# Decoder block: two gated FFNs, causal attention, convolution, adaptive layer norms

A Trainium2 kernel in Tile, and a series of changes to it. Each change is traced through the code, then its result is given.

The kernel carries 512 tokens through a first FFN, an attention branch merged with a 31-tap convolution branch, and a second FFN, each with adaptive modulation and layer norm. Weights are split into F32R high and low parts, so a dense product becomes three matmuls into a PSUM bank, and `load_added` builds the low part with a ScalarE negation and an accumulating DMA. Attention runs as 64 units whose loop interleaves a queue of projection tasks, fetched in a window of `AHEAD` tasks, with convolution taps on VectorE. Tags with fixed `bufs` (`raw` 3, `whi` and `wlo` 5, `g` 4) bound what is live, and Tile adds the semaphores. An instruction given to `tc.keep_in_program_order` is kept behind the other work traced last on its engine when the call is made, while other ready work may move.

## The inputs

The reference program's inputs, by name, type and shape:

~~~text
x: float32 [1, 512, 1024]
c: float32 [1, 1024]
w_ada: float32 [1, 1024, 9216]
b_ada: float32 [1, 9216]
ffn1_w_gu: float32 [1, 1024, 5632]
ffn1_w_down: float32 [1, 2816, 1024]
ln1_g: float32 [1, 1024]
ln1_b: float32 [1, 1024]
w_in: float32 [1, 1024, 7168]
w_sb_out: float32 [1, 1024, 1024]
conv_w: float32 [1, 31, 1024]
conv_b: float32 [1, 1024]
conv_ln_g: float32 [1, 1024]
conv_ln_b: float32 [1, 1024]
w_conv_out: float32 [1, 1024, 1024]
w_out: float32 [1, 1024, 1024]
ln2_g: float32 [1, 1024]
ln2_b: float32 [1, 1024]
ffn2_w_gu: float32 [1, 1024, 5632]
ffn2_w_down: float32 [1, 2816, 1024]
ln3_g: float32 [1, 1024]
ln3_b: float32 [1, 1024]
~~~

## The kernel

This version passes the check below.

~~~python
from contextlib import ExitStack
import concourse.bass as bass
import concourse.tile as tile
from concourse import mybir
from concourse._compat import with_exitstack
F32 = mybir.dt.float32
F32R = mybir.dt.float32r
BF16 = mybir.dt.bfloat16
AF = mybir.ActivationFunctionType
ALU = mybir.AluOpType
PSUM = bass.MemoryType.PSUM
P = 128
S = 512
D = 1024
KC = D // P
NT = S // P
FF = 2816
NF = FF // P
NH = 16
DH = 64
CW = 31
NFIRST = 8
SEG = 2
RES = 4
LATE_AT = (0, 1)
FIRST_DVE = (1, 3)
PIECES = ((0, 512), (512, 1024))
LAG = 2
ADA = 3
TH = 3
AHEAD = 3
CONV_PACE = 2.4
NH_BUF = 4
ALPHA = 2.0 ** 0.25
EPS = 1e-5
QSCALE = 0.125
@with_exitstack
def decoder_block(ctx: ExitStack, tc: tile.TileContext, a: dict, out: bass.AP):
    nc = tc.nc
    core = ctx.enter_context(tc.tile_pool(name="core", bufs=1))
    wts = ctx.enter_context(tc.tile_pool(name="wts", bufs=1))
    banks = {}
    def open_pool(name, side="left", space=None):
        kw = {"space": space} if space is not None else {"side": side}
        cm = tc.tile_pool(name=name, bufs=1, reuse_waits="tile", **kw)
        return cm, cm.__enter__()
    def close_pool(cm):
        cm.__exit__(None, None, None)
    def open_banks(name, **bufs):
        if banks:
            close_pool(banks["cm"])
        banks["cm"], banks["pool"] = open_pool(name, space=PSUM)
        banks["bufs"] = bufs
    def bank(name, tag="ps"):
        return banks["pool"].tile([P, 512], F32, tag=tag, name=name, bufs=banks["bufs"][tag])
    open_banks("psum1", ps=8)
    cvec = core.tile([P, KC], F32, name="cvec")
    vec = core.tile([P, 13 * KC], F32, name="vec")
    sc = core.tile([P, KC], F32, name="silu_c")
    ones = core.tile([P, P], F32, tag="uf", name="ones", bufs=2)
    nc.gpsimd.memset(ones, 1.0)
    ident = core.tile([P, P], F32, name="ident")
    nc.gpsimd.affine_select(ident, ones, [[-1, P]], ALU.is_equal, 0.0, base=0, channel_multiplier=1)
    ones_r = core.tile([P, P], F32R, name="ones_r")
    nc.vector.tensor_copy(ones_r, ones)
    own_token = core.tile([P, S], BF16, name="own_token")
    nc.gpsimd.memset(own_token[:, 0 : S - P], 0.0)
    nc.gpsimd.affine_select(own_token[:, S - P : S], ones, [[1, P]], ALU.is_equal, 0.0, base=0, channel_multiplier=-1)
    mhalf = core.tile([P, 1], F32, name="mhalf")
    nc.gpsimd.memset(mhalf, -0.5)
    b0pair = vec[:, 0:16].rearrange("p (c two) -> p c two", two=2)
    ln_gT = {1: vec[:, 16:24], 2: vec[:, 32:40]}
    ln_bT = {1: vec[:, 24:32], 2: vec[:, 40:48]}
    cv_b = vec[:, 48:56]
    cln_g = vec[:, 56:64]
    cln_b = vec[:, 64:72]
    ada_bT = vec[:, 72:104]
    cv_w = core.tile([P, KC, CW], F32, name="cv_w")
    issued = {}
    def load(dst, src, chain=False):
        ins = nc.sync.dma_start(dst, src).ins
        if "last" in issued:
            tc.add_manual_dep(ins, issued["last"].name,
                              mybir.DependencyInfo(mybir.DependencyClass.NoSync, mybir.DependencyReason.DATA),
                              reason="first loads in order of use")
        if chain:
            issued["last"] = ins
    def split_w(raw, lo_eng):
        hi = wts.tile([P, 1024], F32R, align_bytes=256, tag="whi", name="whi", bufs=5)
        lo = wts.tile([P, 1024], F32R, align_bytes=256, tag="wlo", name="wlo", bufs=5)
        nc.scalar.copy(hi, raw)
        lo_eng.tensor_sub(lo, raw, hi.bitcast(F32))
        return hi, lo
    def raw_tile(src, chain=False):
        raw = wts.tile([P, 1024], F32, tag="raw", name="raw", bufs=3)
        load(raw, src, chain)
        return raw
    def load_w(src, lo_eng=None):
        return split_w(raw_tile(src), lo_eng or nc.gpsimd)
    in_turn = {"on": False}
    def load_added(src):
        raw = raw_tile(src)
        hi = wts.tile([P, 1024], F32R, align_bytes=256, tag="whi", name="whi", bufs=5)
        lo = wts.tile([P, 1024], F32R, align_bytes=256, tag="wlo", name="wlo", bufs=5)
        for make in (lambda: nc.scalar.copy(hi, raw), lambda: nc.scalar.mul(lo, hi.bitcast(F32), -1.0)):
            ins = make()
            if in_turn["on"]:
                tc.keep_in_program_order(ins)
        nc.gpsimd.dma_start(out=lo, in_=src, accum_op=ALU.add)
        return hi, lo
    def load_gated(src, G):
        raw = raw_tile(src)
        nc.gpsimd.tensor_mul(raw, raw, G)
        return split_w(raw, nc.vector)
    def dense(ps, w, u, c0=0, c1=S, k0=0, k1=KC):
        (wh, wl), (uh, ul) = w, u
        for k in range(k0, k1):
            ks = slice(k * P, (k + 1) * P)
            nc.tensor.matmul(ps[:, c0:c1], wh[:, ks], mov(uh, k)[:, c0:c1], start=(k == 0), stop=False)
            nc.tensor.matmul(ps[:, c0:c1], wh[:, ks], mov(ul, k)[:, c0:c1], start=False, stop=False)
            nc.tensor.matmul(ps[:, c0:c1], wl[:, ks], mov(uh, k)[:, c0:c1], start=False, stop=(k == KC - 1))
    def mov(u, k):
        return u[k] if isinstance(u, list) else u[:, k, :]
    def new_u():
        uh = core.tile([P, KC, S], F32R, align_bytes=256, tag="uh", name="uh")
        ul = core.tile([P, KC, S], F32R, align_bytes=256, tag="ul", name="ul")
        return uh, ul
    background = []
    fetches = []
    def bg(n):
        for _ in range(min(n, len(background))):
            background.pop(0)()
    def prefetch(n):
        for _ in range(min(n, len(fetches))):
            fetches.pop(0)()
    def ada_ring(pool, n=ADA):
        def fetch(src):
            got = {}
            def issue():
                got["raw"] = pool.tile([P, D], F32, tag="ada", name="ada", bufs=n)
                load(got["raw"], src)
            fetches.append(issue)
            return got
        return fetch
    mods = {}
    def column_sums(parts, raw, crow):
        w = D // SEG
        for q in range(parts.shape[-1]):
            qs = slice(q * w, (q + 1) * w)
            nc.vector.scalar_tensor_tensor(raw[:, qs], raw[:, qs], 1.0, crow[:, qs], ALU.mult, ALU.mult,
                                           accum_out=parts[:, q : q + 1])
    def ada_columns(pool, ring, m, idx, crow):
        v = core.tile([P, KC], F32, name=f"mod_{m}")
        state = {}
        rows = [ring(a["ada_t"][idx, c]) for c in range(KC)]
        def step(c):
            if c == 0:
                state["parts"] = pool.tile([P, KC, SEG], F32, tag="parts", name="parts", bufs=2)
            column_sums(state["parts"][:, c, :], rows[c]["raw"], crow)
            if c == KC - 1:
                nc.vector.tensor_reduce(v, state["parts"], mybir.AxisListType.X, ALU.add)
                nc.vector.tensor_add(v, v, ada_bT[:, idx * KC : (idx + 1) * KC])
                mods[m] = v
        for c in range(KC):
            background.append(lambda c=c: step(c))
    def ada_row(pool, ring, home, m, idx, factor):
        g = home.tile([P, D], F32, name=f"mod_{m}")
        state = {}
        rows = [ring(a["ada_w"][idx, k]) for k in range(KC)]
        def step(k):
            raw = rows[k]["raw"]
            if k == 0:
                load(g, a["ada_b"][idx : idx + 1, :].broadcast_to([P, D]))
                state["acc"] = pool.tile([P, D], F32, tag="r", name="acc", bufs=2)
                nc.vector.tensor_scalar_mul(state["acc"], raw, sc[:, 0:1])
            else:
                acc = state["acc"]
                nc.vector.scalar_tensor_tensor(acc, raw, sc[:, k : k + 1], acc, ALU.mult, ALU.add)
        def end():
            acc = state["acc"]
            ah = pool.tile([P, D], F32R, tag="r", name="ah", bufs=2)
            nc.scalar.copy(ah, acc)
            for h in range(2):
                hs = slice(h * 512, (h + 1) * 512)
                al = core.tile([P, 512], F32R, tag="uf", name="al", bufs=2)
                nc.vector.tensor_sub(al, acc[:, hs], ah[:, hs].bitcast(F32))
                ps = bank(f"ps_{m}_{h}")
                nc.tensor.matmul(ps, ones_r, ah[:, hs], start=True, stop=False)
                nc.tensor.matmul(ps, ones_r, al, start=False, stop=True)
                nc.vector.tensor_add(g[:, hs], g[:, hs], ps)
            if factor != 1.0:
                nc.scalar.mul(g, g, factor)
            mods[m] = g
        for k in range(KC):
            background.append(lambda k=k: step(k))
        background.append(end)
        fetches.append(lambda: None)
    def affine_vectors(which, msc, msh):
        A = core.tile([P, KC], F32, name=f"A{which}")
        B = core.tile([P, KC], F32, name=f"B{which}")
        nc.vector.scalar_tensor_tensor(A, mods[msc], 1.0, ln_gT[which], ALU.add, ALU.mult)
        nc.vector.scalar_tensor_tensor(B, mods[msc], 1.0, ln_bT[which], ALU.add, ALU.mult)
        nc.vector.tensor_add(B, B, mods[msh])
        return A, B
    x_t = {}
    def residual_stats(pool, t, banks_t):
        r = pool.tile([P, D], F32, tag="r", name="r", bufs=2)
        st = pool.tile([P, 2, 6], F32, tag="st", name="st", bufs=2)
        for i, (c0, c1) in enumerate(PIECES):
            h, cs = c0 // 512, slice(c0, c1)
            nc.vector.tensor_add(r[:, cs], banks_t[h][:, c0 - h * 512 : c1 - h * 512], x_t[t][:, cs])
            nc.vector.bn_stats(st[:, i, :], r[:, cs])
        mv = pool.tile([P, 2], F32, tag="mv", name="mv", bufs=2)
        nc.vector.bn_aggr(mv, st)
        ve = pool.tile([P, 1], F32, tag="ve", name="ve", bufs=2)
        nc.vector.tensor_scalar_add(ve, mv[:, 1:2], EPS)
        rstd = pool.tile([P, 1], F32, tag="rstd", name="rstd", bufs=2)
        nc.gpsimd.tensor_tensor(rstd, ve, mhalf, ALU.pow)
        return r, mv, rstd
    def normalize(pool, t, banks_t):
        r, mv, rstd = residual_stats(pool, t, banks_t)
        n = core.tile([P, D], F32, tag=f"x{t}", name=f"n{t}")
        nc.vector.tensor_scalar(n, r, mv[:, 0:1], rstd, ALU.subtract, ALU.mult)
        x_t[t] = n
    def modulate(t, A, B, u):
        n = x_t[t]
        uh, ul = u
        ts_ = slice(t * P, (t + 1) * P)
        for h in range(2):
            ps = bank("ps_tr", "z" if t < NT - 1 else ("pw", "po")[h]) if "z" in banks["bufs"] else bank("ps_tr")
            for c in range(4):
                cc = 4 * h + c
                nc.tensor.transpose(ps[:, c * P : (c + 1) * P], n[:, cc * P : (cc + 1) * P], ident)
            uf = core.tile([P, 4, P], F32, tag="uf", name="uf", bufs=2)
            for c in range(4):
                cc = 4 * h + c
                nc.scalar.activation(uf[:, c, :], ps[:, c * P : (c + 1) * P], AF.Identity,
                                     bias=B[:, cc : cc + 1], scale=A[:, cc : cc + 1])
            dst = uh[:, 4 * h : 4 * h + 4, ts_]
            nc.scalar.copy(dst, uf)
            nc.vector.tensor_sub(ul[:, 4 * h : 4 * h + 4, ts_], uf, dst.bitcast(F32))
    late = []
    def layer_norm_to_u(pool, t, banks_t, A, B, u):
        normalize(pool, t, banks_t)
        late.append(lambda: modulate(t, A, B, u))
        if 1 <= t <= 2:
            late.pop(0)()
    def finish_x(which, home=None):
        row = {}
        def fetch(v):
            src = a[f"ln{which}_{v}"].broadcast_to([P, D])
            if home is None:
                row[v] = raw_tile(src)
            else:
                row[v] = home["rows"].tile([P, D], F32, tag="lnrow", name="lnrow")
                load(row[v], src)
            nc.scalar.mul(row[v], row[v], ALPHA)
        def apply(t, v):
            if t == 0:
                fetch(v)
            op = nc.gpsimd.tensor_mul if v == "g" else nc.gpsimd.tensor_add
            tc.keep_in_program_order(op(x_t[t], x_t[t], row[v]))
        return [lambda t=t, v=v: apply(t, v) for v in "gb" for t in range(NT)]
    def ln_rows(pool, which):
        rows = []
        for v in "gb":
            row = pool.tile([P, D], F32, tag="ln" + v, name="ln" + v)
            load(row, a[f"ln{which}_{v}"].broadcast_to([P, D]))
            rows.append(row)
        return rows
    def layer_norm_out(pool, t, banks_t, rows):
        r, mv, rstd = residual_stats(pool, t, banks_t)
        o = core.tile([P, D], F32, tag=f"x{t}", name="o")
        g, b = rows
        dve_from = {0: 512, 1: 512, 2: 512}.get(t, 0)
        if dve_from:
            cs = slice(D - dve_from, D)
            shift = pool.tile([P, 1], F32, tag="shift", name="shift", bufs=2)
            nc.vector.scalar_tensor_tensor(shift, mv[:, 0:1], -1.0, rstd, ALU.mult, ALU.mult)
            nc.scalar.activation(o[:, cs], r[:, cs], AF.Identity, bias=shift, scale=rstd)
            nc.gpsimd.tensor_mul(o[:, cs], o[:, cs], g[:, cs])
            nc.gpsimd.tensor_add(o[:, cs], o[:, cs], b[:, cs])
            nc.sync.dma_start(out[t * P : (t + 1) * P, cs], o[:, cs])
        for c0 in range(0, D - dve_from, 512):
            cs = slice(c0, c0 + 512)
            nc.vector.scalar_tensor_tensor(o[:, cs], r[:, cs], mv[:, 0:1], g[:, cs], ALU.subtract, ALU.mult)
            nc.vector.scalar_tensor_tensor(o[:, cs], o[:, cs], rstd, b[:, cs], ALU.mult, ALU.add)
            nc.sync.dma_start(out[t * P : (t + 1) * P, cs], o[:, cs])
    def down(nk, part, w_src, G, tok_done):
        acc = [[bank(f"y{t}{h}") for h in range(2)] for t in range(NT)]
        def products(k, t, w, s, pieces):
            (wh, wl), (sh, sl) = w, s
            tsl = slice(t * P, (t + 1) * P)
            for i, (st, wt) in enumerate(((sh, wh), (sh, wl), (sl, wh))):
                for c0, c1 in pieces:
                    h = c0 // 512
                    nc.tensor.matmul(acc[t][h][:, c0 - h * 512 : c1 - h * 512], st[:, tsl], wt[:, c0:c1],
                                     start=(k == 0 and i == 0 and c0 % 512 == 0),
                                     stop=(k == nk - 1 and i == 2 and c1 % 512 == 0))
        for k in range(nk - RES):
            n = 1 + (k % 4 == 0)
            prefetch(n)
            w = load_gated(w_src(k), G)
            s = part(k)
            for t in range(NT):
                products(k, t, w, s, PIECES)
            bg(n)
        last = [(k, load_gated(w_src(k), G), part(k)) for k in range(nk - RES, nk)]
        for t in range(NT):
            for piece in PIECES:
                for k, w, s in last:
                    products(k, t, w, s, (piece,))
            tok_done(t, acc[t])
    def dense_group(names, srcs, u, first, tags=None):
        ws = [load_w(s, nc.vector if first and i in FIRST_DVE else None) for i, s in enumerate(srcs)]
        pss = [bank(n, tag) for n, tag in zip(names, tags or ["ps"] * len(names))]
        if first:
            for c in range(2):
                for i, (ps, w) in enumerate(zip(pss, ws)):
                    dense(ps, w, u, c * 256, c * 256 + 256)
                    if c == 0 and i in LATE_AT and late:
                        late.pop(0)()
        else:
            for ps, w in zip(pss, ws):
                dense(ps, w, u)
        return pss
    def ffn(which, u, wgu, wdn, gate, first_done, tok_done):
        with tc.tile_pool(name=f"ffn{which}", bufs=1, reuse_waits="tile") as fp:
            sF = [None] * NF
            def gated(j, pa, pg):
                s = fp.tile([P, S], F32, tag="sF", name=f"sF{j}", bufs=NF)
                nc.scalar.activation(s, pa, AF.Silu)
                nc.vector.tensor_mul(s, s, pg)
                sF[j] = s
            j = first_done(gated, fp)
            while j < NF:
                first = which == 2 and j < 2
                n = 1 + j % 2 if which == 1 else 1
                prefetch(n)
                pairs = [j, j + 1] if first else [j]
                names = [f"h{i}{x}" for i in pairs for x in "ag"]
                srcs = [a[wgu][i, x] for i in pairs for x in range(2)]
                pss = dense_group(names, srcs, u, first)
                for q, i in enumerate(pairs):
                    gated(i, pss[2 * q], pss[2 * q + 1])
                j += len(pairs)
                bg(n)
                if which == 1 and j > NF - 2 * NT and j % 2:
                    load_x(j // 2 - (NF // 2 - NT))
            def part(f):
                sh = fp.tile([P, S], F32R, align_bytes=256, tag="sh", name="sh", bufs=RES + 1)
                sl = fp.tile([P, S], F32R, align_bytes=256, tag="sl", name="sl", bufs=RES + 1)
                nc.scalar.copy(sh, sF[f])
                nc.vector.tensor_sub(sl, sF[f], sh.bitcast(F32))
                return sh, sl
            down(NF, part, lambda f: a[wdn][f], mods[gate], tok_done)
    u1 = new_u()
    ln1_cm, lnp = open_pool("ln1")
    crow = lnp.tile([P, D], F32, name="crow")
    nc.sync.dma_start(crow, a["c"].broadcast_to([P, D]))
    nc.gpsimd.dma_start(vec[:, 0 : 2 * KC], a["vecs"][:, 0 : 2 * KC])
    nc.scalar.activation(crow, crow, AF.Silu)
    b1 = core.tile([P, KC, 2], F32, name="b1")
    def first_group(gated, fp):
        pss = [bank(f"first{i}") for i in range(NFIRST)]
        uh, ul = u1
        def ordered(ins):
            tc.keep_in_program_order(ins)
        for k in range(KC):
            parts = fp.tile([P, 2, SEG], F32, tag="parts0", name="parts0", bufs=2)
            xc = fp.tile([P, S], F32, tag="sF", name="xT", bufs=NF)
            load(xc, a["xT"][k], True)
            raw = None if k == 0 else raw_tile(a["gu1_first"][k], True)
            rts = []
            for x in range(2):
                for h in range(2):
                    rt = fp.tile([P, S], F32, tag="sF", name="ada0", bufs=NF)
                    load(rt, a["ada0"][k, x, :, h * 512 : (h + 1) * 512], True)
                    rts.append(rt)
            if k == 0:
                raw = raw_tile(a["gu1_first"][k], True)
            wh = wts.tile([P, 1024], F32R, align_bytes=256, tag="whi", name="whi", bufs=5)
            wl = wts.tile([P, 1024], F32R, align_bytes=256, tag="wlo", name="wlo", bufs=5)
            if k:
                ordered(nc.scalar.copy(wh, raw))
            for x in range(2):
                for h in range(2):
                    rt = rts[2 * x + h]
                    ordered(nc.vector.scalar_tensor_tensor(rt, rt, 1.0, crow[:, h * 512 : (h + 1) * 512], ALU.mult,
                                                           ALU.mult, accum_out=parts[:, x, h : h + 1]))
            m = fp.tile([P, 2], F32, tag="m0", name="m0", bufs=2)
            ordered(nc.vector.tensor_reduce(m, parts, mybir.AxisListType.X, ALU.add))
            if k == 0:
                ordered(nc.vector.tensor_scalar_add(b1[:, :, 0:1], b0pair[:, :, 0:1], 1.0))
                ordered(nc.vector.tensor_copy(b1[:, :, 1:2], b0pair[:, :, 1:2]))
            ordered(nc.vector.tensor_add(m, m, b1[:, k, :]))
            uf = fp.tile([P, S], F32, tag="sF", name="uf0", bufs=NF)
            if k == 0:
                ordered(nc.vector.tensor_scalar(uf, xc, m[:, 0:1], m[:, 1:2], ALU.mult, ALU.add))
                ordered(nc.scalar.copy(wh, raw))
            else:
                ordered(nc.scalar.activation(uf, xc, AF.Identity, bias=m[:, 1:2], scale=m[:, 0:1]))
                ordered(nc.vector.tensor_sub(wl, raw, wh.bitcast(F32)))
            ordered(nc.vector.tensor_copy(uh[:, k, :], uf))
            ordered(nc.vector.tensor_sub(ul[:, k, :], uf, uh[:, k, :].bitcast(F32)))
            if k == 0:
                ordered(nc.vector.tensor_sub(wl, raw, wh.bitcast(F32)))
            for i, ps in enumerate(pss):
                cs = slice(i * P, (i + 1) * P)
                nc.tensor.matmul(ps, wh[:, cs], uh[:, k, :], start=(k == 0), stop=False)
                nc.tensor.matmul(ps, wh[:, cs], ul[:, k, :], start=False, stop=False)
            for i, ps in enumerate(pss):
                cs = slice(i * P, (i + 1) * P)
                nc.tensor.matmul(ps, wl[:, cs], uh[:, k, :], start=False, stop=(k == KC - 1))
        load(cvec, a["cT"])
        load(vec[:, 2 * KC :], a["vecs"][:, 2 * KC :])
        load(cv_w, a["conv_w"])
        nc.scalar.activation(sc, cvec, AF.Silu)
        for q in range(NFIRST // 2):
            gated(q, pss[2 * q], pss[2 * q + 1])
        ring = ada_ring(lnp)
        ada_row(lnp, ring, lnp, "g1", 0, 0.5)
        ada_row(lnp, ring, core, "g2", 1, 1.0)
        ada_columns(lnp, ring, "sh2", 0, crow)
        ada_columns(lnp, ring, "sc2", 1, crow)
        ada_columns(lnp, ring, "sh3", 2, crow)
        ada_columns(lnp, ring, "sc3", 3, crow)
        return NFIRST // 2
    state = {}
    def tok_done1(t, banks_t):
        if t == 0:
            state["ab"] = affine_vectors(1, "sc2", "sh2")
            state["u"] = new_u()
        layer_norm_to_u(lnp, t, banks_t, *state["ab"], state["u"])
    def load_x(t):
        xt = core.tile([P, D], F32, tag=f"x{t}", name=f"x{t}")
        load(xt, a["x"][t])
        nc.scalar.mul(xt, xt, ALPHA)
        x_t[t] = xt
    def begin1(gated, fp):
        return first_group(gated, fp)
    ffn(1, u1, "gu1", "dn1", "g1", begin1, tok_done1)
    close_pool(ln1_cm)
    u2 = state["u"]
    homes = {}
    slow = finish_x(1, homes)
    open_banks("psum2", ps=3, z=2, pw=2, po=1)
    cv_cm, cvp = open_pool("mixconv", "right")
    g_cm, gp = open_pool("mixgate", "right")
    y_cm, yp = open_pool("mixy", "right")
    at_cm, ap_ = open_pool("mixa", "left")
    ysb = []
    cacc = []
    gates = {}
    qk = {}
    vq = {}
    def conv_tasks(j, h, acc):
        accs = [acc, core.tile([P, S], F32, tag="uf", name="cacc2", bufs=2)]
        def tap(i):
            o = accs[i % 2]
            hv = h[:, i : i + S]
            if i == 0:
                ins = nc.vector.tensor_scalar(o, hv, cv_w[:, j, 0:1], cv_b[:, j : j + 1], ALU.mult, ALU.add)
            elif i == 1:
                ins = nc.vector.tensor_scalar_mul(o, hv, cv_w[:, j, 1:2])
            else:
                ins = nc.vector.scalar_tensor_tensor(o, hv, cv_w[:, j, i : i + 1], o, ALU.mult, ALU.add)
            tc.keep_in_program_order(ins)
        for i in range(CW):
            background.append(lambda i=i: tap(i))
        background.append(lambda: nc.vector.tensor_add(acc, acc, accs[1]))
    def parts_of(ps, name, bufs):
        hi = ap_.tile([P, S], F32R, tag=name + "h", name=name + "h", bufs=bufs)
        lo = ap_.tile([P, S], F32R, tag=name + "l", name=name + "l", bufs=bufs)
        nc.scalar.copy(hi, ps)
        nc.vector.tensor_sub(lo, ps, hi.bitcast(F32))
        return hi, lo
    def half_dense(st, name, ks, done):
        if ks == 0:
            st["ps"] = bank(name)
        dense(st["ps"], st["w"], u2, 0, S, ks * 4, ks * 4 + 4)
        if ks == 1:
            done(st["ps"])
    def tile_tasks(src, name, done):
        st = {}
        return [(lambda: st.update(w=load_added(src)), lambda: half_dense(st, name, 0, done)),
                (None, lambda: half_dense(st, name, 1, done))]
    def set_qk(j, x, ps):
        qk[j, x] = parts_of(ps, x, 2)
    def qk_tasks(j):
        out_ = []
        for x, col in (("q", 0), ("k", 8)):
            out_ += tile_tasks(a["w_in"][col + j], x, lambda ps, x=x: set_qk(j, x, ps))
        return out_
    def glu_done(j, pa, pb):
        h = gp.tile([P, CW - 1 + S], F32, tag="g", name="h", bufs=NH_BUF)
        nc.gpsimd.memset(h[:, 0 : CW - 1], 0.0)
        nc.scalar.activation(h[:, CW - 1 :], pb, AF.Sigmoid)
        nc.vector.tensor_mul(h[:, CW - 1 :], h[:, CW - 1 :], pa)
        acc = cvp.tile([P, S], F32, tag="cacc", name=f"cacc{j}", bufs=KC)
        cacc.append(acc)
        conv_tasks(j, h, acc)
    def glu_tasks(j):
        st = {}
        return (tile_tasks(a["w_in"][24 + j], "glua", lambda ps: st.update(a=ps))
                + tile_tasks(a["w_in"][32 + j], "glub", lambda ps: glu_done(j, st["a"], ps)))
    def gate_done(name, j, ps):
        g = homes[name].tile([P, S], F32, tag=name, name=f"{name}{j}", bufs=KC)
        nc.scalar.activation(g, ps, AF.Sigmoid)
        gates[name, j] = g
    def gate_tasks(name, j):
        col = {"ga": 40, "gb": 48}[name]
        return tile_tasks(a["w_in"][col + j], name, lambda ps: gate_done(name, j, ps))
    def v_tasks(q):
        st = {}
        def block(t):
            if t == 0:
                st["h"] = ap_.tile([P, NT, 256], F32R, tag="vh", name="vh", bufs=2)
                st["l"] = ap_.tile([P, NT, 256], F32R, tag="vl", name="vl", bufs=2)
                vq[q] = (st["h"], st["l"])
            if t % 2 == 0:
                st["ps"] = bank("psv")
            ps = st["ps"]
            o = ps[:, (t % 2) * 256 : (t % 2) * 256 + 256]
            tsl = slice(t * P, (t + 1) * P)
            for k in range(KC):
                wh, wl = st["w"][k // 4]
                cs = slice((k % 4) * 256, (k % 4) * 256 + 256)
                nc.tensor.matmul(o, u2[0][:, k, tsl], wh[:, cs], start=(k == 0), stop=False)
                nc.tensor.matmul(o, u2[0][:, k, tsl], wl[:, cs], start=False, stop=False)
                nc.tensor.matmul(o, u2[1][:, k, tsl], wh[:, cs], start=False, stop=(k == KC - 1))
            if t % 2 == 1:
                dst = st["h"][:, t - 1 : t + 1, :]
                pv = ps.rearrange("p (t e) -> p t e", t=2)
                nc.scalar.copy(dst, pv)
                nc.vector.tensor_sub(st["l"][:, t - 1 : t + 1, :], pv, dst.bitcast(F32))
        def fetch():
            st["w"] = [load_added(a["w_v"][q, h]) for h in range(2)]
        return [(fetch if t == 0 else None, lambda t=t: block(t)) for t in range(NT)]
    past = [ap_.tile([P, (tb + 1) * P], F32, name=f"nb{tb}") for tb in range(NT)]
    weights = [ap_.tile([P, (tb + 1) * P], F32, name=f"be{tb}") for tb in range(NT)]
    for tb in range(NT):
        nc.gpsimd.memset(weights[tb][:, (tb + 1) * P - 1 :], 0.0)
    unit = {}
    def att_scores(i):
        j, hh, tb = i // 8, (i // 4) % 2, i % 4
        (qh, ql), (kh, kl) = qk[j, "q"], qk[j, "k"]
        rs = slice(hh * DH, (hh + 1) * DH)
        n = (tb + 1) * P
        tsl = slice(tb * P, (tb + 1) * P)
        z = bank("z", "z")
        nc.tensor.matmul(z[:, :n], qh[rs, tsl], kh[rs, :n], start=True, stop=False)
        nc.tensor.matmul(z[:, :n], qh[rs, tsl], kl[rs, :n], start=False, stop=False)
        nc.tensor.matmul(z[:, :n], ql[rs, tsl], kh[rs, :n], start=False, stop=True)
        nb = past[tb]
        be = weights[tb]
        nc.scalar.activation(nb[:, :n], z[:, :n], AF.Sigmoid, scale=-QSCALE)
        nc.scalar.activation(be[:, : n - 1], z[:, : n - 1], AF.Sigmoid, scale=QSCALE)
        nc.vector.tensor_tensor_scan(
            nb[:, 1:n][:, ::-1], nb[:, 1:n][:, ::-1],
            own_token[:, S - n + 1 : S][:, ::-1], 0.0, ALU.mult, ALU.max)
        nc.gpsimd.tensor_mul(be[:, 0 : n - 1], be[:, 0 : n - 1], nb[:, 1:n])
        unit[i] = be
    def att_transpose(i):
        tb = i % 4
        n = (tb + 1) * P
        be = unit[i]
        pw = bank("pw", "pw")
        for sb in range(tb + 1):
            ss = slice(sb * P, (sb + 1) * P)
            nc.tensor.transpose(pw[:, ss], be[:, ss], ident)
        wh = ap_.tile([P, S], F32R, tag="wTh", name="wTh", bufs=2)
        wl = ap_.tile([P, S], F32R, tag="wTl", name="wTl", bufs=2)
        nc.scalar.copy(wh[:, :n], pw[:, :n])
        nc.vector.tensor_sub(wl[:, :n], pw[:, :n], wh[:, :n].bitcast(F32))
        unit[i] = (wh, wl)
    heads = {}
    def att_values(i):
        j, hh, tb = i // 8, (i // 4) % 2, i % 4
        vh, vl = vq[j // 2]
        wh, wl = unit.pop(i)
        rs = slice(hh * DH, (hh + 1) * DH)
        vs = slice((j % 2) * P + hh * DH, (j % 2) * P + (hh + 1) * DH)
        tsl = slice(tb * P, (tb + 1) * P)
        if tb == 0:
            heads["po"] = bank("po", "po")
            if hh == 0:
                ysb.append(yp.tile([P, S], F32, tag="yF", name=f"yF{j}", bufs=KC))
        po = heads["po"]
        for sb in range(tb + 1):
            ss = slice(sb * P, (sb + 1) * P)
            nc.tensor.matmul(po[0:DH, tsl], vh[:, sb, vs], wh[:, ss], start=(sb == 0), stop=False)
            nc.tensor.matmul(po[0:DH, tsl], vh[:, sb, vs], wl[:, ss], start=False, stop=False)
            nc.tensor.matmul(po[0:DH, tsl], vl[:, sb, vs], wh[:, ss], start=False, stop=(sb == tb))
        if tb == NT - 1:
            nc.scalar.copy(ysb[j][rs, :], po[0:DH, :])
    def run(tasks):
        for pre, products in tasks:
            if pre:
                pre()
            products()
    in_turn["on"] = True
    pq, pk, pa, pb = dense_group(["q", "k", "glua", "glub"], [a["w_in"][c] for c in (0, 8, 24, 32)], u2, True,
                                 ["ps", "ps", "ps", "pw"])
    set_qk(0, "q", pq)
    set_qk(0, "k", pk)
    glu_done(0, pa, pb)
    run(v_tasks(0))
    units = 8 * KC
    urgent, other = [], []
    for j in range(1, KC):
        urgent += [(8 * j - 2, f) for f in qk_tasks(j)]
        if j % 2 == 1 and j < 7:
            urgent += [(8 * j + 8, f) for f in v_tasks(j // 2 + 1)]
        other += glu_tasks(j)
    total = len(urgent) + len(other)
    pace = total / (units + LAG + 1)
    tasks, need = [], []
    nu = no = 0
    while nu + no < total:
        slack = min([(d + 1) * pace - len(tasks) - (x + 1 - nu) for x, (d, _) in enumerate(urgent) if x >= nu],
                    default=0)
        if nu < len(urgent) and (no == len(other) or slack < TH):
            tasks.append(urgent[nu][1])
            need.append(urgent[nu][0] // 8 + (1 if urgent[nu][0] % 8 else 0))
            nu += 1
        else:
            tasks.append(other[no])
            need.append(KC)
            no += 1
    done = fetched = 0
    def advance(to):
        nonlocal done, fetched
        while done < to:
            while fetched < min(done + AHEAD, len(tasks)):
                if tasks[fetched][0]:
                    tasks[fetched][0]()
                fetched += 1
            tasks[done][1]()
            done += 1
    for i in range(units + LAG + 1):
        if i < units:
            advance(max([done] + [x + 1 for x in range(done, len(tasks)) if need[x] <= i // 8]))
            att_scores(i)
        advance((i + 1) * len(tasks) // (units + LAG + 1))
        if i > LAG:
            att_values(i - LAG - 1)
        if LAG <= i < units + LAG:
            att_transpose(i - LAG)
        bg(int((i + 1) * CONV_PACE) - int(i * CONV_PACE))
    in_turn["on"] = False
    close_pool(at_cm)
    t_cm, mp = open_pool("mixt", "left")
    b_cm, bp = open_pool("mixb", "left")
    tF = []
    homes.update(ga=mp, rows=bp)
    def parts_t(srcs):
        hs, ls = [], []
        for j, src in enumerate(srcs):
            h_ = bp.tile([P, S], F32R, align_bytes=256, tag="ph", name=f"ph{j}", bufs=KC)
            l_ = bp.tile([P, S], F32R, align_bytes=256, tag="pl", name=f"pl{j}", bufs=KC)
            nc.scalar.copy(h_, src)
            nc.vector.tensor_sub(l_, src, h_.bitcast(F32))
            hs.append(h_)
            ls.append(l_)
        return hs, ls
    yp2 = parts_t(ysb)
    close_pool(y_cm)
    n_cm, homes["gb"] = open_pool("mixgb", "right")
    open_banks("psum3", ps=8)
    normed = {}
    def conv_normalize(t):
        tsl = slice(t * P, (t + 1) * P)
        st = bp.tile([P, 2, 6], F32, tag="cst", name="cst", bufs=2)
        n = [gp.tile([P, S], F32, tag="g", name="cn", bufs=NH_BUF) for _ in range(2)]
        pts = []
        for h in range(2):
            pt = bank("pt")
            for c in range(4):
                nc.tensor.transpose(pt[:, c * P : (c + 1) * P], cacc[4 * h + c][:, tsl], ident)
            nc.vector.bn_stats(st[:, h, :], pt)
            pts.append(pt)
        mv = bp.tile([P, 2], F32, tag="cmv", name="cmv", bufs=2)
        nc.vector.bn_aggr(mv, st)
        ve = bp.tile([P, 1], F32, tag="cve", name="cve", bufs=2)
        nc.vector.tensor_scalar_add(ve, mv[:, 1:2], EPS)
        rstd = bp.tile([P, 1], F32, tag="crs", name="crs", bufs=2)
        nc.gpsimd.tensor_tensor(rstd, ve, mhalf, ALU.pow)
        for h in range(2):
            nc.vector.tensor_scalar(n[h], pts[h], mv[:, 0:1], rstd, ALU.subtract, ALU.mult)
        normed[t] = n
    def conv_swish(t):
        tsl = slice(t * P, (t + 1) * P)
        n = normed[t]
        for h in range(2):
            pb = bank("ptb")
            for c in range(4):
                cc = 4 * h + c
                nc.tensor.transpose(pb[:, c * P : (c + 1) * P], n[h][:, c * P : (c + 1) * P], ident)
            for c in range(4):
                cc = 4 * h + c
                nc.scalar.activation(cacc[cc][:, tsl], pb[:, c * P : (c + 1) * P], AF.Silu,
                                     bias=cln_b[:, cc : cc + 1], scale=cln_g[:, cc : cc + 1])
    def sb_done(j, ps):
        t = gates["ga", j]
        nc.vector.tensor_mul(t, t, ps)
        tF.append(t)
    def merge_done(j, ps):
        g = gates["gb", j]
        nc.vector.tensor_mul(g, g, ps)
        nc.vector.tensor_add(tF[j], tF[j], g)
    def proj_tasks(name, w, u, j, done):
        st = {}
        def half(ks):
            if ks == 0:
                st["ps"] = bank(name)
            dense(st["ps"], st["w"], u, 0, S, ks * 4, ks * 4 + 4)
            if ks == 1:
                done(j, st["ps"])
        return [(lambda: st.update(w=load_added(w[j])), lambda: half(0)), (None, lambda: half(1))]
    def sb(j):
        return proj_tasks("ysb", a["w_sb"], yp2, j, sb_done)
    first_part = []
    for j in range(KC):
        first_part += gate_tasks("ga", j) + sb(j)
    for j in range(KC // 2):
        first_part += gate_tasks("gb", j)
    queue = first_part + [t for j in range(KC // 2, KC) for t in gate_tasks("gb", j)]
    def advance_b(n):
        nonlocal done, fetched
        for _ in range(n):
            while fetched < min(done + AHEAD, len(queue)):
                if queue[fetched][0]:
                    queue[fetched][0]()
                fetched += 1
            queue[done][1]()
            done += 1
    done = fetched = 0
    taps = len(background)
    n1 = len(first_part) - 2
    for i in range(len(first_part)):
        advance_b(1)
        bg(min(n1, i + 1) * taps // n1 - min(n1, i) * taps // n1)
        if i % 2 and slow:
            slow.pop(0)()
    assert not background
    conv_normalize(0)
    advance_b(1)
    conv_normalize(1)
    conv_swish(0)
    advance_b(1)
    conv_normalize(2)
    conv_swish(1)
    advance_b(1)
    conv_normalize(3)
    conv_swish(2)
    advance_b(1)
    conv_swish(3)
    advance_b(len(queue) - done)
    cp2 = parts_t(cacc)
    for j in range(KC):
        run(proj_tasks("ycv", a["w_cv"], cp2, j, merge_done))
    close_pool(b_cm)
    close_pool(n_cm)
    close_pool(g_cm)
    close_pool(cv_cm)
    h_cm, hp = open_pool("mixh", "right")
    l_cm, lnp2 = open_pool("ln2", "left")
    def part2(k):
        h_ = hp.tile([P, S], F32R, align_bytes=256, tag="mh", name="mh", bufs=RES)
        l_ = hp.tile([P, S], F32R, align_bytes=256, tag="ml", name="ml", bufs=RES)
        nc.scalar.copy(h_, tF[k])
        nc.vector.tensor_sub(l_, tF[k], h_.bitcast(F32))
        return h_, l_
    def tok_done2(t, banks_t):
        if t == 0:
            state["ab"] = affine_vectors(2, "sc3", "sh3")
            state["u"] = new_u()
        layer_norm_to_u(lnp2, t, banks_t, *state["ab"], state["u"])
    down(KC, part2, lambda k: a["w_out"][k], mods["g2"], tok_done2)
    close_pool(l_cm)
    close_pool(t_cm)
    close_pool(h_cm)
    u3 = state["u"]
    with tc.tile_pool(name="ln3", bufs=1, reuse_waits="tile") as lnp3:
        ada_row(lnp3, ada_ring(lnp3, 2), lnp3, "g3", 2, 0.5)
        background.extend(finish_x(2))
        last = {}
        def tok_done3(t, banks_t):
            if t == 0:
                last["rows"] = ln_rows(lnp3, 3)
            layer_norm_out(lnp3, t, banks_t, last["rows"])
        ffn(2, u3, "gu2", "dn2", "g3", lambda gated, fp: 0, tok_done3)
    close_pool(banks["cm"])
def _layout(inputs):
    import numpy as np
    i = {k: np.asarray(v) for k, v in inputs.items()}
    def c(v):
        return np.ascontiguousarray(v)
    def tiles(w):
        n = w.shape[1] // P
        return c(w.reshape(KC, P, n, P).transpose(2, 1, 0, 3)).reshape(n, P, KC * P)
    def cols(v):
        return v.reshape(-1, P).T
    x = i["x"][0]
    ada = i["w_ada"][0].reshape(KC, P, 9, KC, P)
    ada_b = i["b_ada"][0].reshape(9, D)
    b0 = np.stack([cols(ada_b[1]), cols(ada_b[0])], axis=-1).reshape(P, 2 * KC)
    rows, columns = [2, 5, 8], [3, 4, 6, 7]
    ada_t = ada.transpose(2, 3, 4, 0, 1).reshape(9, KC, P, D)
    gu1 = i["ffn1_w_gu"][0].reshape(KC, P, 2, NF, P)
    first = gu1[:, :, :, : NFIRST // 2].transpose(0, 1, 3, 2, 4)
    vecs = [b0] + [cols(i[n][0]) for n in
                   ("ln1_g", "ln1_b", "ln2_g", "ln2_b", "conv_b", "conv_ln_g", "conv_ln_b")]
    vecs = np.concatenate(vecs + [cols(ada_b[n]) for n in columns], axis=1)
    w_in = i["w_in"][0]
    wv = w_in[:, 2048:3072].reshape(2, 4, P, 4, 256).transpose(3, 0, 2, 1, 4)
    def gu(w):
        return c(w.reshape(KC, P, 2, NF, P).transpose(3, 2, 1, 0, 4)).reshape(NF, 2, P, D)
    return {
        "cT": c(cols(i["c"][0])),
        "vecs": c(vecs),
        "conv_w": c(i["conv_w"][0].T.reshape(KC, P, CW).transpose(1, 0, 2)),
        "x": c(x.reshape(NT, P, D)),
        "xT": c(x.T.reshape(KC, P, S)),
        "c": c(i["c"][0].reshape(1, D)),
        "ada0": c(ada_t[[1, 0]].transpose(1, 0, 2, 3)),
        "ada_t": c(ada_t[columns]),
        "ada_w": c(ada[:, :, rows].transpose(2, 0, 1, 3, 4)).reshape(3, KC, P, D),
        "ada_b": c(ada_b[rows]),
        "gu1_first": c(first).reshape(KC, P, D),
        "gu1": gu(i["ffn1_w_gu"][0]),
        "dn1": c(i["ffn1_w_down"][0].reshape(NF, P, D)),
        "w_in": tiles(w_in),
        "w_v": c(wv).reshape(4, 2, P, D),
        "w_sb": tiles(i["w_sb_out"][0]),
        "w_cv": tiles(i["w_conv_out"][0]),
        "w_out": c(i["w_out"][0].reshape(KC, P, D)),
        "gu2": gu(i["ffn2_w_gu"][0]),
        "dn2": c(i["ffn2_w_down"][0].reshape(NF, P, D)),
        "ln1_g": c(i["ln1_g"]), "ln1_b": c(i["ln1_b"]),
        "ln2_g": c(i["ln2_g"]), "ln2_b": c(i["ln2_b"]),
        "ln3_g": c(i["ln3_g"]), "ln3_b": c(i["ln3_b"]),
    }
def kernel(**inputs):
    import concourse.bacc as bacc
    from concourse.bass_utils import run_bass_kernel_spmd
    arrays = {f"in_{k}": v for k, v in _layout(inputs).items()}
    nc = bacc.Bacc("TRN2", target_bir_lowering=False, num_devices=1)
    aps = {k[3:]: nc.dram_tensor(k, v.shape, mybir.dt.from_np(v.dtype), kind="ExternalInput").ap()
           for k, v in arrays.items()}
    out = nc.dram_tensor("out_0", (S, D), F32, kind="ExternalOutput").ap()
    with tile.TileContext(nc) as tc:
        decoder_block(tc, aps, out)
    r = run_bass_kernel_spmd(nc, [arrays], core_ids=[0])
    return r.results[0]["out_0"].reshape(1, S, D)
~~~

## The check

Each version is built for the chip and then run in the instruction-level simulator with its race detector on. The run must end, and the outputs must be finite and agree with the reference within bounds. A version can fail by a data race (a PSUM bank conflict among them), a semaphore race, a deadlock, NaN or inf, wrong values, a read of memory that it has not written, or a refusal by the build. The simulator fills memory that was never written with NaN and refuses most reads of bytes that still belong to an earlier tile. Tile gives a tile its slot at its first write; tiles of one tag take their slots in the order in which the code first writes them, while other ready work may be reordered; a deadlock over slots is found when the kernel is built.

## Change 1, to the kernel above

~~~diff
--- before.py
+++ after.py
@@ -102,9 +102,9 @@
         raw = raw_tile(src)
         hi = wts.tile([P, 1024], F32R, align_bytes=256, tag="whi", name="whi", bufs=5)
         lo = wts.tile([P, 1024], F32R, align_bytes=256, tag="wlo", name="wlo", bufs=5)
-        for make in (lambda: nc.scalar.copy(hi, raw), lambda: nc.scalar.mul(lo, hi.bitcast(F32), -1.0)):
-            ins = make()
-            if in_turn["on"]:
+        steps = [nc.scalar.copy(hi, raw), nc.scalar.mul(lo, hi.bitcast(F32), -1.0)]
+        if in_turn["on"]:
+            for ins in steps:
                 tc.keep_in_program_order(ins)
         nc.gpsimd.dma_start(out=lo, in_=src, accum_op=ALU.add)
         return hi, lo
@@ -469,12 +469,6 @@
         for i in range(CW):
             background.append(lambda i=i: tap(i))
         background.append(lambda: nc.vector.tensor_add(acc, acc, accs[1]))
-    def parts_of(ps, name, bufs):
-        hi = ap_.tile([P, S], F32R, tag=name + "h", name=name + "h", bufs=bufs)
-        lo = ap_.tile([P, S], F32R, tag=name + "l", name=name + "l", bufs=bufs)
-        nc.scalar.copy(hi, ps)
-        nc.vector.tensor_sub(lo, ps, hi.bitcast(F32))
-        return hi, lo
     def half_dense(st, name, ks, done):
         if ks == 0:
             st["ps"] = bank(name)
@@ -485,8 +479,30 @@
         st = {}
         return [(lambda: st.update(w=load_added(src)), lambda: half_dense(st, name, 0, done)),
                 (None, lambda: half_dense(st, name, 1, done))]
+    past = [ap_.tile([P, (tb + 1) * P], F32, name=f"nb{tb}") for tb in range(NT)]
+    half = [slice(0, DH), slice(DH, P)]
+    qlow = [[ap_.tile([P, S], F32R, **({} if i + hh else {"align_bytes": 256}), name=f"ql{i}{hh}") for hh in range(2)]
+            for i in range(2)]
+    zero = past[-1]
+    nc.gpsimd.memset(zero, 0.0)
+    for set_ in qlow:
+        for hh in range(2):
+            nc.scalar.copy(set_[hh][half[1 - hh], :], zero[half[1 - hh], :])
     def set_qk(j, x, ps):
-        qk[j, x] = parts_of(ps, x, 2)
+        both = []
+        for hh in range(2):
+            own, other = half[hh], half[1 - hh]
+            t = ap_.tile([P, S], F32R, tag=f"{x}{hh}", name=f"{x}{hh}", bufs=2)
+            nc.scalar.copy(t[own, :], ps[own, :])
+            if x == "q":
+                low = qlow[j % 2][hh]
+                nc.vector.tensor_sub(low[own, :], ps[own, :], t[own, :].bitcast(F32))
+                nc.scalar.copy(t[other, :], ps[own, :])
+                both.append((t, low))
+            else:
+                nc.vector.tensor_sub(t[other, :], ps[own, :], t[own, :].bitcast(F32))
+                both.append(t)
+        qk[j, x] = both
     def qk_tasks(j):
         out_ = []
         for x, col in (("q", 0), ("k", 8)):
@@ -515,9 +531,8 @@
         st = {}
         def block(t):
             if t == 0:
-                st["h"] = ap_.tile([P, NT, 256], F32R, tag="vh", name="vh", bufs=2)
-                st["l"] = ap_.tile([P, NT, 256], F32R, tag="vl", name="vl", bufs=2)
-                vq[q] = (st["h"], st["l"])
+                for j in (2 * q, 2 * q + 1):
+                    vq[j] = [ap_.tile([P, NT, P], F32R, tag="v" + x, name="v" + x, bufs=3) for x in "hl"]
             if t % 2 == 0:
                 st["ps"] = bank("psv")
             ps = st["ps"]
@@ -530,28 +545,27 @@
                 nc.tensor.matmul(o, u2[0][:, k, tsl], wl[:, cs], start=False, stop=False)
                 nc.tensor.matmul(o, u2[1][:, k, tsl], wh[:, cs], start=False, stop=(k == KC - 1))
             if t % 2 == 1:
-                dst = st["h"][:, t - 1 : t + 1, :]
                 pv = ps.rearrange("p (t e) -> p t e", t=2)
-                nc.scalar.copy(dst, pv)
-                nc.vector.tensor_sub(st["l"][:, t - 1 : t + 1, :], pv, dst.bitcast(F32))
+                for j in range(2):
+                    h_, l_ = vq[2 * q + j]
+                    dst, part = h_[:, t - 1 : t + 1, :], pv[:, :, j * P : (j + 1) * P]
+                    nc.scalar.copy(dst, part)
+                    nc.vector.tensor_sub(l_[:, t - 1 : t + 1, :], part, dst.bitcast(F32))
         def fetch():
             st["w"] = [load_added(a["w_v"][q, h]) for h in range(2)]
         return [(fetch if t == 0 else None, lambda t=t: block(t)) for t in range(NT)]
-    past = [ap_.tile([P, (tb + 1) * P], F32, name=f"nb{tb}") for tb in range(NT)]
     weights = [ap_.tile([P, (tb + 1) * P], F32, name=f"be{tb}") for tb in range(NT)]
     for tb in range(NT):
         nc.gpsimd.memset(weights[tb][:, (tb + 1) * P - 1 :], 0.0)
     unit = {}
     def att_scores(i):
         j, hh, tb = i // 8, (i // 4) % 2, i % 4
-        (qh, ql), (kh, kl) = qk[j, "q"], qk[j, "k"]
-        rs = slice(hh * DH, (hh + 1) * DH)
+        (q1, q2), k12 = qk[j, "q"][hh], qk[j, "k"][hh]
         n = (tb + 1) * P
         tsl = slice(tb * P, (tb + 1) * P)
         z = bank("z", "z")
-        nc.tensor.matmul(z[:, :n], qh[rs, tsl], kh[rs, :n], start=True, stop=False)
-        nc.tensor.matmul(z[:, :n], qh[rs, tsl], kl[rs, :n], start=False, stop=False)
-        nc.tensor.matmul(z[:, :n], ql[rs, tsl], kh[rs, :n], start=False, stop=True)
+        nc.tensor.matmul(z[:, :n], q1[:, tsl], k12[:, :n], start=True, stop=False)
+        nc.tensor.matmul(z[:, :n], q2[:, tsl], k12[:, :n], start=False, stop=True)
         nb = past[tb]
         be = weights[tb]
         nc.scalar.activation(nb[:, :n], z[:, :n], AF.Sigmoid, scale=-QSCALE)
@@ -577,10 +591,10 @@
     heads = {}
     def att_values(i):
         j, hh, tb = i // 8, (i // 4) % 2, i % 4
-        vh, vl = vq[j // 2]
+        vh, vl = vq[j]
         wh, wl = unit.pop(i)
         rs = slice(hh * DH, (hh + 1) * DH)
-        vs = slice((j % 2) * P + hh * DH, (j % 2) * P + (hh + 1) * DH)
+        vs = rs
         tsl = slice(tb * P, (tb + 1) * P)
         if tb == 0:
             heads["po"] = bank("po", "po")
~~~

The change collects both ScalarE instructions of `load_added` before ordering them, stacks high and low q/k parts over 128 partitions, and stores v per head pair. Two things are to be checked: whether each `vh`/`vl` tile beyond the third can get its slot without waiting on work held behind it, and whether `tc.keep_in_program_order`, called after both `steps` exist, still records a satisfiable order.

`v_tasks(q)` first writes the tiles of pairs 2q and 2q+1 in block 1, so `vq[3]` is the fourth `vh` tile and takes the slot of `vq[0]`. That slot is freed by `att_values(7)`, whose inputs come from `qk[0]` and `vq[0]`, both made before the loop, and `att_values` is not marked. The three slots hold.

`steps` builds the copy and the mul before the first call, and `in_turn["on"] = True` stands ahead of `run(v_tasks(0))`. When the copy is handed over, the mul is already traced on ScalarE, so the copy is kept behind it. The mul reads `hi`, which only that copy writes, so neither can issue.

A `raw` slot is freed by its copy. The two `w_v` loads and the first loop task's load keep all three, and the next load waits for ever. Without `vq[0]`, units 0 and 1 keep both `wTh` slots, units 2 and 3 keep both `pw` banks, and taps kept behind unit 2's `wTl` subtraction leave four `h` tiles in `g`.

Verdict: it deadlocks.

Result: the version deadlocked.

~~~text
DeadlockException: Deadlock detected!
Tile h_5809 (needed by I-5810, InstMemset from kernel.py::513) is waiting for a slot of tag 'g' of pool 'mixgate' (bufs=4); all of that tag's slots are held by h_3153, h_3979, h_4723, h_5467.
Tile raw_3297 (needed by I-3298, InstDMACopy from kernel.py::81) is waiting for a slot of tag 'raw' (without tag= or offset=, a tile's tag is its name) of pool 'wts' (bufs=3); all of that tag's slots are held by raw_3159, raw_3166, raw_3290.
Tile wTh_3467 (needed by I-3469, InstTensorCopy from kernel.py::588) is waiting for a slot of tag 'wTh' (without tag= or offset=, a tile's tag is its name) of pool 'mixa' (bufs=2); all of that tag's slots are held by wTh_3377, wTh_3426.
[cut]
~~~

## Change 2, to the kernel above

~~~diff
--- before.py
+++ after.py
@@ -102,9 +102,9 @@
         raw = raw_tile(src)
         hi = wts.tile([P, 1024], F32R, align_bytes=256, tag="whi", name="whi", bufs=5)
         lo = wts.tile([P, 1024], F32R, align_bytes=256, tag="wlo", name="wlo", bufs=5)
-        for make in (lambda: nc.scalar.copy(hi, raw), lambda: nc.scalar.mul(lo, hi.bitcast(F32), -1.0)):
-            ins = make()
-            if in_turn["on"]:
+        steps = [nc.scalar.copy(hi, raw), nc.scalar.mul(lo, hi.bitcast(F32), -1.0)]
+        if in_turn["on"]:
+            for ins in steps:
                 tc.keep_in_program_order(ins)
         nc.gpsimd.dma_start(out=lo, in_=src, accum_op=ALU.add)
         return hi, lo
@@ -245,15 +245,10 @@
         late.append(lambda: modulate(t, A, B, u))
         if 1 <= t <= 2:
             late.pop(0)()
-    def finish_x(which, home=None):
+    def finish_x(which):
         row = {}
         def fetch(v):
-            src = a[f"ln{which}_{v}"].broadcast_to([P, D])
-            if home is None:
-                row[v] = raw_tile(src)
-            else:
-                row[v] = home["rows"].tile([P, D], F32, tag="lnrow", name="lnrow")
-                load(row[v], src)
+            row[v] = raw_tile(a[f"ln{which}_{v}"].broadcast_to([P, D]))
             nc.scalar.mul(row[v], row[v], ALPHA)
         def apply(t, v):
             if t == 0:
@@ -442,8 +437,7 @@
     ffn(1, u1, "gu1", "dn1", "g1", begin1, tok_done1)
     close_pool(ln1_cm)
     u2 = state["u"]
-    homes = {}
-    slow = finish_x(1, homes)
+    slow = finish_x(1)
     open_banks("psum2", ps=3, z=2, pw=2, po=1)
     cv_cm, cvp = open_pool("mixconv", "right")
     g_cm, gp = open_pool("mixgate", "right")
@@ -599,7 +593,6 @@
             if pre:
                 pre()
             products()
-    in_turn["on"] = True
     pq, pk, pa, pb = dense_group(["q", "k", "glua", "glub"], [a["w_in"][c] for c in (0, 8, 24, 32)], u2, True,
                                  ["ps", "ps", "ps", "pw"])
     set_qk(0, "q", pq)
@@ -653,7 +646,7 @@
     t_cm, mp = open_pool("mixt", "left")
     b_cm, bp = open_pool("mixb", "left")
     tF = []
-    homes.update(ga=mp, rows=bp)
+    homes = {"ga": mp}
     def parts_t(srcs):
         hs, ls = [], []
         for j, src in enumerate(srcs):
~~~

The change takes the layer-norm rows of `finish_x` from the `raw` ring, never turns `in_turn` on, and builds both `load_added` instructions before the ordering test. Two things are to be checked: whether weight loads can proceed while `row[v]` holds one of three `raw` slots, and whether the unordered `whi`/`wlo` writes during attention always leave a schedule in which slots become free.

`slow` holds eight steps, popped at odd `i` of the 40-task loop over `first_part`. The `g` row is fetched at `i` = 1 and read last at `i` = 7; the `b` row lives from 9 to 15. One of three `raw` slots is thus taken, and two remain for `load_added`, where the copy traced next to each load frees its slot. The multiplies and adds by a row need only `row[v]` and `x_t[t]` and are kept behind earlier work, so they wait for no later load.

`in_turn` stays `{"on": False}`, so the loop over `steps` never runs and marks nothing. Tiles of `whi` and `wlo` are first written in code order. Of the 68 attention tasks, three are in the fetch window; the most live pairs are a `glua` pair spread over tasks 0 to 13, two `w_v` pairs and one more: four in five slots.

Each new pair therefore takes a slot whose products are traced earlier. Those products drain too: the third `v_tasks` fills its tiles at `i` = 22, after `att_values(15)` at `i` = 18. Program order is itself a schedule.

Verdict: it passes the check.

Result: the version passed the check.

## Change 3, on top of change 2

~~~diff
--- before.py
+++ after.py
@@ -102,9 +102,9 @@
         raw = raw_tile(src)
         hi = wts.tile([P, 1024], F32R, align_bytes=256, tag="whi", name="whi", bufs=5)
         lo = wts.tile([P, 1024], F32R, align_bytes=256, tag="wlo", name="wlo", bufs=5)
-        steps = [nc.scalar.copy(hi, raw), nc.scalar.mul(lo, hi.bitcast(F32), -1.0)]
-        if in_turn["on"]:
-            for ins in steps:
+        for make in (lambda: nc.scalar.copy(hi, raw), lambda: nc.scalar.mul(lo, hi.bitcast(F32), -1.0)):
+            ins = make()
+            if in_turn["on"]:
                 tc.keep_in_program_order(ins)
         nc.gpsimd.dma_start(out=lo, in_=src, accum_op=ALU.add)
         return hi, lo
@@ -631,6 +631,7 @@
                 fetched += 1
             tasks[done][1]()
             done += 1
+    in_turn["on"] = True
     for i in range(units + LAG + 1):
         if i < units:
             advance(max([done] + [x + 1 for x in range(done, len(tasks)) if need[x] <= i // 8]))
~~~

The change restores the create-then-order loop in `load_added` and turns `in_turn` on just before the attention loop. Two things are to be checked: whether the ordered `hi` and `lo` writes can follow the unordered ones of `v_tasks(0)` without a cycle over `whi`/`wlo` slots, and whether the unordered loads after attention progress while `row[v]` holds a `raw` slot.

`in_turn["on"] = True` follows `run(v_tasks(0))`, so the four pairs of `dense_group` and the two of `v_tasks(0)` are unmarked. The sixth pair needs a `whi` slot that the group held, and the group's products that free one are traced before it. The first marked copy belongs to the first loop task; the ScalarE work it is kept behind was traced earlier and waits for nothing traced later.

Inside `load_added`, `ins = make()` builds the copy and the call follows while the mul does not yet exist. The mul is then built and kept behind the copy, in the direction of its read of `hi`. With three tasks in the window, live pairs peak at four: the split `glua` pair, two `w_v` pairs and one more. Five slots cover that, and each release is traced earlier.

After the loop `in_turn["on"] = False` lets the gate and projection loads float. `row[v]` holds one `raw` slot over four multiplies or four adds that need only `x_t[t]` and the row. The other two slots rotate, each freed by its load's copy, so both places hold.

Verdict: it passes the check.

Result: the version passed the check.

## Change 4, to the kernel above

~~~diff
--- before.py
+++ after.py
@@ -469,12 +469,6 @@
         for i in range(CW):
             background.append(lambda i=i: tap(i))
         background.append(lambda: nc.vector.tensor_add(acc, acc, accs[1]))
-    def parts_of(ps, name, bufs):
-        hi = ap_.tile([P, S], F32R, tag=name + "h", name=name + "h", bufs=bufs)
-        lo = ap_.tile([P, S], F32R, tag=name + "l", name=name + "l", bufs=bufs)
-        nc.scalar.copy(hi, ps)
-        nc.vector.tensor_sub(lo, ps, hi.bitcast(F32))
-        return hi, lo
     def half_dense(st, name, ks, done):
         if ks == 0:
             st["ps"] = bank(name)
@@ -485,8 +479,30 @@
         st = {}
         return [(lambda: st.update(w=load_added(src)), lambda: half_dense(st, name, 0, done)),
                 (None, lambda: half_dense(st, name, 1, done))]
+    past = [ap_.tile([P, (tb + 1) * P], F32, name=f"nb{tb}") for tb in range(NT)]
+    half = [slice(0, DH), slice(DH, P)]
+    qlow = [[ap_.tile([P, S], F32R, **({} if i + hh else {"align_bytes": 256}), name=f"ql{i}{hh}") for hh in range(2)]
+            for i in range(2)]
+    zero = past[-1]
+    nc.gpsimd.memset(zero, 0.0)
+    for set_ in qlow:
+        for hh in range(2):
+            nc.scalar.copy(set_[hh][half[1 - hh], :], zero[half[1 - hh], :])
     def set_qk(j, x, ps):
-        qk[j, x] = parts_of(ps, x, 2)
+        both = []
+        for hh in range(2):
+            own, other = half[hh], half[1 - hh]
+            t = ap_.tile([P, S], F32R, tag=f"{x}{hh}", name=f"{x}{hh}", bufs=2)
+            nc.scalar.copy(t[own, :], ps[own, :])
+            if x == "q":
+                low = qlow[j % 2][hh]
+                nc.vector.tensor_sub(low[own, :], ps[own, :], t[own, :].bitcast(F32))
+                nc.scalar.copy(t[other, :], ps[own, :])
+                both.append((t, low))
+            else:
+                nc.vector.tensor_sub(t[other, :], ps[own, :], t[own, :].bitcast(F32))
+                both.append(t)
+        qk[j, x] = both
     def qk_tasks(j):
         out_ = []
         for x, col in (("q", 0), ("k", 8)):
@@ -515,9 +531,8 @@
         st = {}
         def block(t):
             if t == 0:
-                st["h"] = ap_.tile([P, NT, 256], F32R, tag="vh", name="vh", bufs=2)
-                st["l"] = ap_.tile([P, NT, 256], F32R, tag="vl", name="vl", bufs=2)
-                vq[q] = (st["h"], st["l"])
+                for j in (2 * q, 2 * q + 1):
+                    vq[j] = [ap_.tile([P, NT, P], F32R, tag="v" + x, name="v" + x, bufs=3) for x in "hl"]
             if t % 2 == 0:
                 st["ps"] = bank("psv")
             ps = st["ps"]
@@ -530,28 +545,27 @@
                 nc.tensor.matmul(o, u2[0][:, k, tsl], wl[:, cs], start=False, stop=False)
                 nc.tensor.matmul(o, u2[1][:, k, tsl], wh[:, cs], start=False, stop=(k == KC - 1))
             if t % 2 == 1:
-                dst = st["h"][:, t - 1 : t + 1, :]
                 pv = ps.rearrange("p (t e) -> p t e", t=2)
-                nc.scalar.copy(dst, pv)
-                nc.vector.tensor_sub(st["l"][:, t - 1 : t + 1, :], pv, dst.bitcast(F32))
+                for j in range(2):
+                    h_, l_ = vq[2 * q + j]
+                    dst, part = h_[:, t - 1 : t + 1, :], pv[:, :, j * P : (j + 1) * P]
+                    nc.scalar.copy(dst, part)
+                    nc.vector.tensor_sub(l_[:, t - 1 : t + 1, :], part, dst.bitcast(F32))
         def fetch():
             st["w"] = [load_added(a["w_v"][q, h]) for h in range(2)]
         return [(fetch if t == 0 else None, lambda t=t: block(t)) for t in range(NT)]
-    past = [ap_.tile([P, (tb + 1) * P], F32, name=f"nb{tb}") for tb in range(NT)]
     weights = [ap_.tile([P, (tb + 1) * P], F32, name=f"be{tb}") for tb in range(NT)]
     for tb in range(NT):
         nc.gpsimd.memset(weights[tb][:, (tb + 1) * P - 1 :], 0.0)
     unit = {}
     def att_scores(i):
         j, hh, tb = i // 8, (i // 4) % 2, i % 4
-        (qh, ql), (kh, kl) = qk[j, "q"], qk[j, "k"]
-        rs = slice(hh * DH, (hh + 1) * DH)
+        (q1, q2), k12 = qk[j, "q"][hh], qk[j, "k"][hh]
         n = (tb + 1) * P
         tsl = slice(tb * P, (tb + 1) * P)
         z = bank("z", "z")
-        nc.tensor.matmul(z[:, :n], qh[rs, tsl], kh[rs, :n], start=True, stop=False)
-        nc.tensor.matmul(z[:, :n], qh[rs, tsl], kl[rs, :n], start=False, stop=False)
-        nc.tensor.matmul(z[:, :n], ql[rs, tsl], kh[rs, :n], start=False, stop=True)
+        nc.tensor.matmul(z[:, :n], q1[:, tsl], k12[:, :n], start=True, stop=False)
+        nc.tensor.matmul(z[:, :n], q2[:, tsl], k12[:, :n], start=False, stop=True)
         nb = past[tb]
         be = weights[tb]
         nc.scalar.activation(nb[:, :n], z[:, :n], AF.Sigmoid, scale=-QSCALE)
@@ -577,10 +591,10 @@
     heads = {}
     def att_values(i):
         j, hh, tb = i // 8, (i // 4) % 2, i % 4
-        vh, vl = vq[j // 2]
+        vh, vl = vq[j]
         wh, wl = unit.pop(i)
         rs = slice(hh * DH, (hh + 1) * DH)
-        vs = slice((j % 2) * P + hh * DH, (j % 2) * P + (hh + 1) * DH)
+        vs = rs
         tsl = slice(tb * P, (tb + 1) * P)
         if tb == 0:
             heads["po"] = bank("po", "po")
~~~

The change stacks high and low q/k parts over 128 partitions, so scores take two matmuls, and stores v per head pair in three slots. Two things are to be checked: whether each new `vh`/`vl` tile gets its slot without waiting on `att_values` reads held behind it, and whether the `t` and `qlow` halves, zeros included, give exactly the three former products.

`v_tasks(1)` is at tasks 5 to 8 of 68, and its block 1 is traced at `i` = 6. There `vq[3]` needs the slot of `vq[0]`, freed by `att_values(7)`, traced at `i` = 10. Units 0 to 7 read `qk[0]` and `vq[0]`, both built before the loop, and no attention instruction is marked, so they pass the waiting copy. Later `vq[5]` waits for units 16 to 23 and `vq[7]` for units 32 to 39; their `qk[2]`, `vq[2]`, `qk[4]` and `vq[4]` come from tasks ahead of the waiting ones. No wait returns to its start.

For a head, `t` of q holds the high part in both halves, and `t` of k holds high in `own` and low in `other`. `q1` against `k12` over 128 partitions gives high·high plus high·low.

`low` holds the low part in `own` and zeros in `other`, so `q2` gives low·high plus nothing. The zeros come from `zero` before `past[-1]` is reused, and `set_qk` writes only `low[own, :]`. These are the three products, in one bank with one `start`.

Verdict: it passes the check.

Result: the version passed the check.
